# A change to a kernel

A Trainium2 kernel in Tile for eight cores. Each change is traced through the code before it is run; then its result is given, and at the end why.

## The inputs

From the reference program:

~~~python
D_MODEL = 1024
BATCH = 1
SEQ = 512
DEPTH = 2
CHUNK = 64
Q_BLOCK = 128
MEM_LEN = 256
BRANCH_D = D_MODEL // 2
N_BRANCH = 3
CONV_D = BRANCH_D
CONV_K = 31
DIFF_HEADS = 4
DIFF_DH = D_MODEL // 16
DIFF_VD = 2 * DIFF_DH
DIFF_D = DIFF_HEADS * DIFF_VD
GMLP_D = BRANCH_D
GMLP_GROUPS = 4
GMLP_GD = GMLP_D // GMLP_GROUPS
GMLP_CHUNK = 128
N_REL_BUCKETS = 32
REL_MAX_DIST = 128
XATTN_HEADS = 4
XATTN_DH = D_MODEL // 8
XATTN_D = XATTN_HEADS * XATTN_DH
D_FF = 2816
FFN_K = 3
EPS = 1e-6
NEG_INF = -1e30
COL_A = 2 * CONV_D
COL_QK = DIFF_HEADS * 2 * DIFF_DH
COL_V = DIFF_D
COL_C = 2 * GMLP_D
COL_G = N_BRANCH * D_MODEL
IN_COLS = COL_A + 2 * COL_QK + COL_V + COL_C + COL_G
SPLITS = (COL_A, COL_A + COL_QK, COL_A + 2 * COL_QK, COL_A + 2 * COL_QK + COL_V, COL_A + 2 * COL_QK + COL_V + COL_C)
kernel_name = 'hybrid_chunk_causal_encoder'
~~~

The reference program's inputs, by name, type and shape, before any split over the cores:

~~~text
x: bfloat16 [1, 512, 1024]
mem: bfloat16 [1, 256, 1024]
rel_bias: bfloat16 [32, 4]
norm_mix_g: bfloat16 [2, 1024]
w_in: bfloat16 [2, 1024, 6656]
gate_b: bfloat16 [2, 3, 1024]
conv_w: bfloat16 [2, 31, 512]
conv_b: bfloat16 [2, 512]
conv_ln_g: bfloat16 [2, 512]
conv_ln_b: bfloat16 [2, 512]
lam_q1: bfloat16 [2, 64]
lam_k1: bfloat16 [2, 64]
lam_q2: bfloat16 [2, 64]
lam_k2: bfloat16 [2, 64]
subln_g: bfloat16 [2, 128]
gmlp_ln_g: bfloat16 [2, 512]
gmlp_ln_b: bfloat16 [2, 512]
w_s: bfloat16 [2, 4, 128, 128]
b_s: bfloat16 [2, 4, 128]
w_br: bfloat16 [2, 3, 512, 1024]
w_out: bfloat16 [2, 1024, 1024]
norm_xattn_g: bfloat16 [2, 1024]
norm_mem_g: bfloat16 [2, 1024]
w_xq: bfloat16 [2, 1024, 512]
w_xkv: bfloat16 [2, 1024, 1024]
w_xo: bfloat16 [2, 512, 1024]
norm_ffn_g: bfloat16 [2, 1024]
w_up: bfloat16 [2, 1024, 5632]
ffn_conv_w: bfloat16 [2, 3, 5632]
ffn_conv_b: bfloat16 [2, 5632]
w_down: bfloat16 [2, 2816, 1024]
norm_final_g: bfloat16 [1024]
~~~

## The kernel

This version passes the check below. Parts that the changes do not touch are left out, as marked.

~~~python
import math
from contextlib import ExitStack
import numpy as np
import ml_dtypes
from concourse import mybir
import concourse.bass as bass
BF = mybir.dt.bfloat16
F32 = mybir.dt.float32
FH = mybir.dt.float16
AF = mybir.ActivationFunctionType
ALU = mybir.AluOpType
AX = mybir.AxisListType
G = [list(range(8))]
DEPTH = 2
EPS = 1e-6
# ... lines 16 to 31 left out
def kernel(tc, ins, outs):
    nc = tc.nc
    bf = ml_dtypes.bfloat16
    pid = nc.partition_id()
# ... lines 36 to 42 left out
    oh_d = nc.inline_tensor(oh[0:32].astype(bf), name="c_b")
# ... lines 44 to 47 left out
    cm_d = nc.inline_tensor(cm.astype(bf), name="c_dyn")
    wvec_d = nc.dram_tensor("wvec_scratch", [1, 640], BF)
# ... lines 50 to 66 left out
    ):
# ... lines 68 to 70 left out
        def tr_tile(shape=(128, 512), dt=FH):
            return pt.tile(list(shape), dt, name="tr")
        def bcast_load(eng, tile_ap, src_ap, n):
            eng.dma_start(out=tile_ap, in_=src_ap.unsqueeze(0).to_broadcast([n] + list(src_ap.shape)))
        xb = cp.tile([128, 512], BF, name="xb")
        nc.sync.dma_start(out=xb[0:64, :], in_=ins["x"][0][:, 0:512])
        nc.sync.dma_start(out=xb[64:128, :], in_=ins["x"][0][:, 512:1024])
        mhalf = cp.tile([128, 4], F32, name="mhalf")
        nc.gpsimd.memset(mhalf[:], -0.5)
        warm = cp.tile([128, 1], F32, name="warm")
        nc.scalar.activation(out=warm[:], in_=mhalf[:, 0:1], func=AF.Exp)
        cA = cp.tile([128, 448], BF, name="cA")
        nc.sync.dma_start(out=cA[:], in_=cA_d[:, :])
        ident, flip, id2 = cA[:, 0:128], cA[:, 128:256], cA[:, 256:320]
        def gb_load(src, nm, eng):
            t = cp.tile([128, 2, 512], BF, name=nm)
# ... lines 87 to 93 stand in the diff
        def load_win_a(l):
            w = ins["w_in"][l]
            wqk = wp.tile([128, 8, 128], BF, name="wqk")
            ld.dma_start(out=wqk[:, :, 0:64], in_=kview(w[:, bass.ds(1024 + pid * 64, 64)]))
            ld.dma_start(out=wqk[:, :, 64:128], in_=kview(w[:, bass.ds(1536 + pid * 64, 64)]))
            W["wqk"] = wqk
        def load_wv(l):
            w = ins["w_in"][l]
            wa = wp.tile([128, 8, 128], BF, name="wa")
            ld.dma_start(out=wa[:, :, 0:64], in_=kview(w[:, bass.ds(pid * 64, 64)]))
            ld.dma_start(out=wa[:, :, 64:128], in_=kview(w[:, bass.ds(512 + pid * 64, 64)]))
            W["wa"] = wa
            wv = wp.tile([128, 8, 128], BF, name="wv")
            ld.dma_start(out=wv[:], in_=kview(w[:, bass.ds(2048 + (pid // 2) * 128, 128)]))
            W["wv"] = wv
        def load_wg(l, which=(2, 0, 1)):
            w = ins["w_in"][l]
            if which[0] == 2:
                wg_ = wp.tile([128, 3, 8, 128], BF, name="wg")
                W["wg"] = wg_
            for i in which:
                ld.dma_start(out=W["wg"][:, i, :, :], in_=kview(w[:, bass.ds(3584 + 1024 * i + pid * 128, 128)]))
        def load_wc(l, which=(0, 1, 2, 3)):
            w = ins["w_in"][l]
            if which[0] == 0:
                wc_ = wp.tile([128, 8, 1024], BF, name="wc", tag="wc")
                W["wc"] = wc_
            for q in which:
                ld.dma_start(out=W["wc"][:, 2 * q:2 * q + 2, :], in_=kview(w[256 * q:256 * q + 256, 2560:3584]))
        def load_br(l, which=(2, 0, 1)):
            if which[0] == 2:
                wbr_ = wp.tile([128, 3, 4, 1024], BF, name="wbr", tag="wbr")
                W["br"] = wbr_
            wbr = W["br"]
            for i in which:
                for q in range(2):
                    ld.dma_start(out=wbr[:, i, 2 * q:2 * q + 2, :], in_=kview(ins["w_br"][l, i][256 * q:256 * q + 256, :]))
        def load_out(l):
            wout = wp.tile([128, 8, 1024], BF, name="wout")
            for q in range(4):
                ld.dma_start(out=wout[:, 2 * q:2 * q + 2, :], in_=kview(ins["w_out"][l][256 * q:256 * q + 256, :]))
            W["out"] = wout
        def load_x(l):
            wxx = wp.tile([128, 8192], BF, name="wxx", tag="wc")
            wxq = wxx[:, 0:4096].rearrange("p (k f) -> p k f", k=8)
            wxo = wxx[:, 4096:8192].rearrange("p (k f) -> p k f", k=4)
            for q in range(2):
                ld.dma_start(out=wxq[:, 4 * q:4 * q + 4, :], in_=kview(ins["w_xq"][l][512 * q:512 * q + 512, :]))
            for q in range(2):
                ld.dma_start(out=wxo[:, 2 * q:2 * q + 2, :], in_=kview(ins["w_xo"][l][256 * q:256 * q + 256, :]))
            W["x"] = (wxq, wxo)
        def load_ffn(l):
            wff = wp.tile([128, 8704], BF, name="wff", tag="wbr")
            wup = wff[:, 0:5632].rearrange("p (k f) -> p k f", k=8)
            wdn = wff[:, 5632:8704].rearrange("p (k f) -> p k f", k=3)
            for gq in range(2):
                for q in range(2):
                    ld.dma_start(out=wup[:, 4 * q:4 * q + 4, 352 * gq:352 * gq + 352],
                                 in_=kview(ins["w_up"][l][512 * q:512 * q + 512, bass.ds(2816 * gq + pid * 352, 352)]))
            ld.dma_start(out=wdn[:, 0:2, :], in_=kview(ins["w_down"][l][0:256, :]))
            ld.dma_start(out=wdn[:96, 2, :], in_=ins["w_down"][l][256:352, :])
            W["ffn"] = (wup, wdn)
# ... lines 156 to 180 stand in the diff
        nc.vector.tensor_scalar(out=id2h[:], in0=id2, scalar1=0.5, scalar2=None, op0=ALU.mult)
        glu = ap_.tile([128, 544], FH, name="glu")
        nc.gpsimd.memset(glu[:], 0.0)
        ones = cp.tile([1, 128], BF, name="ones")
        nc.gpsimd.memset(ones[:], 1.0)
        def rstd_of(src, p, n, scale, eps):
            v = tp.tile([128, 4], F32, name="rv")
            nc.vector.tensor_scalar(out=v[:p, :n], in0=src, scalar1=scale, scalar2=eps, op0=ALU.mult, op1=ALU.add)
            r = tp.tile([128, 4], F32, name="rr")
            nc.gpsimd.tensor_tensor(out=r[:p, :n], in0=v[:p, :n], in1=mhalf[:p, :n], op=ALU.pow)
            return r
        X = ap_.tile([128, 512], F32, name="X")
        nc.vector.tensor_copy(out=X[:], in_=xb[:])
        HV = (slice(0, 256), slice(256, 512))
        def add_X(ps, c):
            for q in HV:
                nc.vector.scalar_tensor_tensor(out=X[:, q], in0=ps[:, q], scalar=c, in1=X[:, q], op0=ALU.mult, op1=ALU.add)
# ... lines 198 to 218 left out
                trf = pt.tile([128, 256], F32, name="tr")
# ... lines 220 to 227 left out
        def keep_warm(rhs, n):
            ps = po.tile([128, 512], F32, name="warm_ps", tag="o_ps")
            for _ in range(n):
                nc.tensor.matmul(ps[:], lhsT=identh[:], rhs=rhs, start=True, stop=True)
        def norm_T(gt, nm):
            ss = square_sum()
            h = gained(gt)
            trf, r = transp_and_rstd(h, ss)
            rb = mm_tile()
            nc.tensor.matmul(rb[:, 0:64], lhsT=r[:, 0:1].to_broadcast([128, 128]), rhs=id2h[:], start=True, stop=True)
            rbs = tp.tile([128, 64], F32, name="rbs")
            nc.scalar.copy(out=rbs[:], in_=rb[:, 0:64])
            hs = ap_.tile([128, 512], FH, name=nm)
            for q in range(2):
                nc.vector.tensor_tensor(out=hs[:, 256 * q:256 * q + 256].rearrange("p (m t) -> p m t", m=4),
                                        in0=trf[q][:].rearrange("p (m t) -> p m t", m=4),
                                        in1=rbs[:].unsqueeze(1).to_broadcast([128, 4, 64]), op=ALU.mult)
            return hs
        def kt_of(m):
            return 4 * (m % 2) + m // 2
        def allgather(dst, src, pat="R p f -> S p R f"):
            with tc.collective(replica_groups=G, shared_outs=[dst], sems=1) as cc:
                inc = cc.remote_dma_broadcast_einops(dst, src, remote_sem=cc.sems[0], repeat=pat)
                cc.wait_inc(cc.sems[0], inc, acquire=[dst])
        def allgather_T(dst, src):
            sv = src[:].rearrange("p (m f) -> p m f", m=8)
            with tc.collective(replica_groups=G, shared_outs=[dst[:]], sems=2) as cc:
                incs = [cc.remote_dma_broadcast_einops(dst[:, 4 * q:4 * q + 4, :], sv[:, 4 * q:4 * q + 4, :], remote_sem=cc.sems[q],
                                                       repeat="R p m f -> S p m (R f)") for q in range(2)]
                for q in range(2):
                    cc.wait_inc(cc.sems[q], incs[q], acquire=[dst[:, 4 * q:4 * q + 4, :]])
        def alltoall(dst, src, pat="R p S f -> S p R f"):
# ... lines 260 to 304 stand in the diff
        nc.tensor.matmul(wv_ps[0:1, :], lhsT=tab[:, 0:1], rhs=onehot[:, 0:512], start=True, stop=True)
        nc.tensor.matmul(wv_ps2[0:1, 0:128], lhsT=tab[:, 0:1], rhs=onehot[:, 512:640], start=True, stop=True)
# ... lines 307 to 343 stand in the diff
                nc.vector.tensor_scalar(out=tok[:, 128 * a:128 * a + 128], in0=pkv[:, 128 * a:128 * a + 128], scalar1=mr[:, a:a + 1], scalar2=None, op0=ALU.mult)
            return tok
        def mem_kv_fin(l, tok):
            trk = pt.tile([128, 256], F32, name="tr")
            for a in range(2):
                nc.tensor.transpose(trk[:, 128 * a:128 * a + 128], tok[:, 128 * a:128 * a + 128], identf[:])
            nc.vector.tensor_scalar(out=tok[:], in0=tok[:], scalar1=selt[:, 1:2], scalar2=None, op0=ALU.mult)
            tk2 = tp.tile([128, 256], F32, name="tk2", tag="thT", bufs=1)
# ... lines 352 to 375 stand in the diff
            for l in range(DEPTH):
                tr = tr_tile(dt=BF)
                for g in range(4):
                    nc.tensor.transpose(tr[:, 64 * g:64 * g + 64], wsl[:, 4 * l + g, :], ident[0:64, 0:64])
                t = cp.tile([128, 4, 64], BF, name=f"wsT{l}")
                nc.vector.tensor_tensor(out=t[:], in0=tr[:, 0:256].rearrange("p (g t) -> p g t", g=4),
                                        in1=dynt[:, 0:64].unsqueeze(1).to_broadcast([128, 4, 64]), op=ALU.mult)
                wsT.append(t)
        def setup_lam():
            subg = cp.tile([128, 2], F32, name="subg")
            tr = tr_tile(dt=BF)
            nc.tensor.transpose(tr[:, 0:2], sgr[:], ident[0:2, 0:2])
            neglam = cp.tile([64, 2], F32, name="neglam")
            lp = ap_.tile([64, 4, 64], F32, name="lp", tag="xPT")
            nc.vector.tensor_tensor(out=lp[:].rearrange("p (a b) c -> p a b c", a=2), in0=lamt[:, 0:2, :, :], in1=lamt[:, 2:4, :, :], op=ALU.mult)
            ls = cp.tile([64, 4], F32, name="ls")
# ... lines 392 to 400 left out
        def load_fc():
            fcr = ap_.tile([4, 2, 2, 352], BF, name="fcr", tag="dR")
            for gq in range(2):
                nc.sync.dma_start(out=fcr[0:3, :, gq, :], in_=ins["ffn_conv_w"][:, :, bass.ds(2816 * gq + pid * 352, 352)].rearrange("l t c -> t l c"))
                nc.sync.dma_start(out=fcr[3:4, :, gq, :], in_=ins["ffn_conv_b"][:, bass.ds(2816 * gq + pid * 352, 352)].unsqueeze(0))
            return fcr
        def setup_fc(fcr):
            fc = cp.tile([128, 6, 8], F32, name="fc")
            tr = tr_tile(dt=BF)
# ... lines 410 to 432 left out
        for l in range(DEPTH):
# ... lines 434 to 443 left out
            def u_part():
                u_ps = mm_tile((128, 512))
                for g in range(4):
                    for m in range(8):
                        nc.tensor.matmul(u_ps[:, 64 * g:64 * g + 64], lhsT=wc[:, kt_of(m), 128 * g:128 * g + 128], rhs=hs[:, 64 * m:64 * m + 64],
                                         start=(m == 0), stop=(m == 7))
                u2 = ap_.tile([128, 256], F32, name="u2")
                gelu2(u_ps[:, 0:256], u2[:], (128, 256))
                return u2
            def v_mm():
                v_ps = mm_tile()
                for m in range(8):
                    nc.tensor.matmul(v_ps[:], lhsT=hT[:, m, bass.ds((pid // 2) * 128, 128)], rhs=wc[:, kt_of(m), 512:1024], start=(m == 0), stop=(m == 7))
                return v_ps
            def v_gelu(v_ps):
                v2 = tp.tile([128, 512], F32, name="v2", bufs=1)
                gelu2(v_ps[:], v2[:], (128, 512))
                return v2
            def v_norm(v2):
# ... lines 463 to 466 left out
                r = rstd_of(mv[:, 1:2], 128, 1, 1.0, 4 * EPS)
                vh = tp.tile([128, 512], F32, name="vh", bufs=1)
                nc.vector.scalar_tensor_tensor(out=vh[:], in0=v2[:], scalar=mv[:, 0:1], in1=P_glg[:, l, :], op0=ALU.subtract, op1=ALU.mult)
                vn = tp.tile([128, 512], FH, name="vn", bufs=1)
                nc.vector.scalar_tensor_tensor(out=vn[:], in0=vh[:], scalar=r[:, 0:1], in1=P_glb[:, l, :], op0=ALU.mult, op1=ALU.add)
                return vn
            if l > 0:
                u2 = u_part()
                keep_warm(hs[:], 3)
            ps = mm_tile()
            for m in range(8):
                nc.tensor.matmul(ps[:], lhsT=wqk[:, kt_of(m), :], rhs=hT[:, m, :], start=(m == 0), stop=(m == 7))
            qT = ap_.tile([64, 512], FH, name="qT")
            kT = ap_.tile([64, 512], FH, name="kT")
            nc.scalar.activation(out=qT[:], in_=ps[0:64, :], func=AF.Identity, scale=0.125)
            nc.vector.tensor_copy(out=kT[:], in_=ps[64:128, :])
# ... lines 483 to 488 stand in the diff
            prs, spss = {}, {}
            def score(i):
                n = 128 * (i + 1)
                s_ps = mm_tile()
                nc.tensor.matmul(s_ps[:, 0:n], lhsT=flip, rhs=Bt[:, 384 - 128 * i:512], start=True, stop=False)
                nc.tensor.matmul(s_ps[:, 0:n], lhsT=qT[:, 128 * i:128 * i + 128], rhs=kT[:, 0:n], start=False, stop=True)
                spss[i] = s_ps
            def soft(i):
                n = 128 * (i + 1)
                s_ps = spss[i]
                nm = tp.tile([128, 1], F32, name="nmax")
                nc.vector.tensor_reduce(out=nm[:], in_=s_ps[:, 0:n], axis=AX.X, op=ALU.max, negate=True)
                pr = tp.tile([128, n], FH, name=f"prob{i}", bufs=1)
                nc.scalar.activation(out=pr[:], in_=s_ps[:, 0:n], func=AF.Exp, bias=nm[:], accum_out=sm[:, i:i + 1])
                prs[i] = pr
            def glu_part():
                nc.vector.scalar_tensor_tensor(out=glu[0:64, 30:542], in0=tb[:], scalar=1.0, in1=ps[0:64, :], op0=ALU.add, op1=ALU.mult)
                nc.vector.tensor_copy(out=glu[64:128, 29:541], in_=glu[0:64, 30:542])
            score(3)
            soft(3)
# ... lines 509 to 524 stand in the diff
                    nc.tensor.matmul(psv[:, 128 * t:128 * t + 128], lhsT=hT[:, m, 128 * t:128 * t + 128], rhs=wv[:, kt_of(m), :],
                                     start=(m == 0), stop=(m == 7))
            V = ap_.tile([128, 4, 128], FH, name="V")
            nc.scalar.copy(out=V[:].rearrange("p a b -> p (a b)"), in_=psv[:])
            PTs = {}
            def ptr(i):
                n = 128 * (i + 1)
                tr = tr_tile()
                for j in range(i + 1):
                    nc.tensor.transpose(tr[:, 128 * j:128 * j + 128], prs[i][:, 128 * j:128 * j + 128], identh[:])
                PTi = ap_.tile([128, i + 1, 128], FH, name=f"PT{i}")
                nc.vector.tensor_copy(out=PTi[:, 0:i + 1, :].rearrange("p a b -> p (a b)"), in_=tr[:, 0:n])
                PTs[i] = PTi
            c_ps = mm_tile()
            def conv(b):
                nc.tensor.matmul(c_ps[:, 64 * b:64 * b + 64], lhsT=ones[:], rhs=cbt[:, l, :], start=True, stop=False)
# ... lines 541 to 554 left out
            o_s = ap_.tile([64, 4, 2, 128], F32, name="o_s", tag="xPT32")
            for hh in range(2):
                nc.vector.tensor_tensor(out=o_s[:, :, hh, :], in0=o_ps[64 * hh:64 * hh + 64, :, :],
                                        in1=ri[64 * hh:64 * hh + 64, :].unsqueeze(2).to_broadcast([64, 4, 128]), op=ALU.mult)
            exch(1, oR[:], o_s[:].rearrange("p i h v -> p (i h) v"))
            conv(3)
            c_s = ap_.tile([64, 4, 2, 64], FH, name="c_s")
            for hh in range(2):
# ... lines 563 to 592 stand in the diff
                ps = mm_tile()
                for m in range(8):
                    nc.tensor.matmul(ps[:], lhsT=wg[:, i, kt_of(m), :], rhs=hT[:, m, :], start=(m == 0), stop=(m == 7))
                nc.scalar.activation(out=gs[:, i, :, :].rearrange("p s t -> p (s t)"), in_=ps[:], func=AF.Tanh, scale=0.5,
                                     bias=gbias[:, 3 * l + i:3 * l + i + 1])
                exch(2 + i, gR[:, i, :, :], gs[:, i, :, :])
            def sv_part():
                sv_ps = mm_tile()
                for g in range(4):
                    nc.tensor.matmul(sv_ps[:, 64 * g:64 * g + 64], lhsT=ones[:], rhs=bsl[:, 4 * l + g, :], start=True, stop=False)
                    nc.tensor.matmul(sv_ps[:, 64 * g:64 * g + 64], lhsT=vn[:, 128 * g:128 * g + 128], rhs=wsT[l][:, g, :], start=False, stop=True)
                ycT = ap_.tile([128, 4, 64], FH, name="ycT")
                nc.vector.tensor_tensor(out=ycT[:].rearrange("p a b -> p (a b)"), in0=sv_ps[:, 0:256], in1=u2[:], op=ALU.mult)
# ... lines 606 to 612 left out
            ojk = tp.tile([64, 128], FH, name="ojk", bufs=1)
            for k in range(4):
                nc.scalar.activation(out=ojk[:], in_=od[:, k, :], func=AF.Square, accum_out=oss[:, k:k + 1])
# ... lines 616 to 622 left out
            rc = rstd_of(mv[:, 1:2], 64, 1, 1.0, EPS)
            ro = rstd_of(oss[:], 64, 4, 1.0 / 128, EPS)
            za = tp.tile([64, 512], F32, name="za", bufs=1)
            nc.vector.tensor_scalar(out=za[:], in0=cRf, scalar1=mv[:, 0:1], scalar2=rc[:64, 0:1], op0=ALU.subtract, op1=ALU.mult)
            rdg = tp.tile([64, 4, 64], F32, name="rdg", bufs=1)
# ... lines 628 to 633 stand in the diff
                for f in range(8):
                    for k in range(4):
                        nc.tensor.matmul(b_ps[:, 64 * f:64 * f + 64], lhsT=wbr[:, i, k, 128 * f:128 * f + 128], rhs=yT[:, k, :],
                                         start=(k == 0), stop=(k == 3))
                return b_ps
            def gmul(out, i, b_ps, q):
                nc.vector.scalar_tensor_tensor(out=out[:, q], in0=gR[:, i, :, :].rearrange("p r t -> p (r t)")[:, q], scalar=1.0,
                                               in1=b_ps[:, q], op0=ALU.add, op1=ALU.mult)
            ALL = slice(0, 512)
            bC = br(2, ycT)
            trz = pt.tile([128, 256], F32, name="tr")
            for k in range(4):
                nc.tensor.transpose(trz[:, 64 * k:64 * k + 64], za[:, 128 * k:128 * k + 128], identf[0:64, 0:64])
            zT = tp.tile([128, 4, 64], F32, name="zT", bufs=1)
            thT = tp.tile([128, 4, 64], F32, name="thT", bufs=1)
# ... lines 649 to 652 left out
            tr = pt.tile([128, 256], F32, name="tr")
# ... lines 654 to 661 left out
            mC = tp.tile([128, 512], F32, name="mC", bufs=1)
            gmul(mC, 2, bC, ALL)
            bB = br(1, ybT)
            mB = tp.tile([128, 512], F32, name="mB", bufs=1, tag="v2")
            gmul(mB, 1, bB, ALL)
            nc.vector.tensor_tensor(out=mC[:], in0=mC[:], in1=mB[:], op=ALU.add)
            bA = br(0, yaT)
            mA = tp.tile([128, 512], F32, name="mA", bufs=1, tag="vh")
            mT = ap_.tile([128, 8, 64], FH, name="mT")
            mTf = mT[:].rearrange("p a b -> p (a b)")
            for q in HV:
                gmul(mA, 0, bA, q)
                nc.vector.tensor_tensor(out=mTf[:, q], in0=mA[:, q], in1=mC[:, q], op=ALU.add)
            w_ps = mm_tile()
            for f in range(8):
                for h in range(2):
                    nc.tensor.matmul(w_ps[64 * h:64 * h + 64, :], lhsT=mT[:, f, :], rhs=wout[:, f, 512 * h:512 * h + 512],
# ... lines 679 to 685 stand in the diff
            keep_warm(mTf, 3)
            add_X(w_ps, 0.25)
            dbg(f"xmix{l}", X[:])
            load_ffn(l)
            if l == 0:
                load_win_a(1)
                load_wv(1)
                load_wg(1)
            wxq, wxo = W["x"]
            h2f = gained(G_x[:, l, :])
            ss = square_sum()
            trf, r = transp_and_rstd(h2f, ss)
            h2 = ap_.tile([128, 2, 512], FH, name="h2")
            for i, q in enumerate(HV):
                nc.scalar.copy(out=h2[:, 0, q], in_=trf[i][:])
                nc.vector.tensor_tensor(out=h2[:, 1, q], in0=trf[i][:], in1=h2[:, 0, q], op=ALU.subtract)
# ... lines 702 to 704 left out
            for g in range(4):
                for hl in range(2):
                    for m in range(8):
                        nc.tensor.matmul(q_ps[:, 64 * g:64 * g + 64], lhsT=wxq[:, kt_of(m), 128 * g:128 * g + 128], rhs=h2[:, hl, 64 * m:64 * m + 64],
                                         start=(m + hl == 0), stop=(m + hl == 8))
            xq = ap_.tile([128, 2, 4, 64], FH, name="xq")
            xqh = xq[:, 0].rearrange("p a b -> p (a b)")
            nc.scalar.copy(out=xqh, in_=q_ps[:, 0:256])
            nc.vector.tensor_tensor(out=xq[:, 1].rearrange("p a b -> p (a b)"), in0=q_ps[:, 0:256], in1=xqh, op=ALU.subtract)
            nm = tp.tile([128, 2], F32, name="xnm")
            xp = tp.tile([128, 2, 256], FH, name="xp", bufs=1)
            sm = tp.tile([128, 2], F32, name="xsm")
            ri = tp.tile([128, 2], F32, name="xri")
            tr = tr_tile()
            xPT = ap_.tile([128, 4, 128], FH, name="xPT")
            s_pss = []
            for j in range(2):
                s_ps = mm_tile()
                s_pss.append(s_ps)
# ... lines 724 to 730 stand in the diff
            keep_warm(xq[:].rearrange("p a b c -> p (a b c)"), 4)
            for j in range(2):
                nc.vector.reciprocal(out=ri[:, j:j + 1], in_=sm[:, j:j + 1])
                nc.vector.tensor_scalar(out=xp[:, j, :], in0=xp[:, j, :], scalar1=ri[:, j:j + 1], scalar2=None, op0=ALU.mult)
                for mt in range(2):
                    o = (2 * j + mt) * 128
                    nc.tensor.transpose(tr[:, o:o + 128], xp[:, j, 128 * mt:128 * mt + 128], identh[:])
                if j == 0:
                    nc.vector.tensor_copy(out=xPT[:, 0:2, :].rearrange("p a b -> p (a b)"), in_=tr[:, 0:256])
                else:
                    nc.scalar.copy(out=xPT[:, 2:4, :].rearrange("p a b -> p (a b)"), in_=tr[:, 256:512])
            xo_ps = mm_tile()
            xoT = ap_.tile([128, 4, 64], FH, name="xoT")
# ... lines 744 to 750 stand in the diff
            for k in range(4):
                for h in range(2):
                    nc.tensor.matmul(ps[64 * h:64 * h + 64, :], lhsT=xoT[:, k, :], rhs=wxo[:, k, 512 * h:512 * h + 512], start=(k == 0), stop=(k == 3))
            add_X(ps, 1.0)
            dbg(f"xatt{l}", X[:])
            h3 = norm_T(G_f[:, l, :], "hs3")
            keep_warm(h3[:], 6)
            hF = ap_.tile([128, 8, 512], FH, name="hT2", tag="hT")
            allgather_T(hF, h3)
            if l == 0:
                fc = setup_fc(fcr)
                hold(hF[0:1, 7, 0:8])
                load_out(1)
                load_wc(1)
            wup, wdn = W["ffn"]
            acts = []
            def conv_taps(ps, y, f, t0, t1, base):
# ... lines 768 to 770 left out
                for d in (1, 2):
                    lo = max(t0, d)
# ... lines 773 to 802 left out
            ds_ = ap_.tile([128, 8, 512], FH, name="ds_", tag="hT")
            dR = ap_.tile([128, 8, 512], FH, name="dR")
            for S0 in (0, 4):
                pss = {}
                for js in ((0, 1), (2,)):
                    for S in range(S0, S0 + 4):
# ... lines 809 to 817 left out
                        if js[0] == 2:
                            if S % 2 == 0:
                                nc.vector.tensor_copy(out=ds_[:, S, :], in_=ps[:])
                            else:
                                nc.scalar.copy(out=ds_[:, S, :], in_=ps[:])
            with tc.collective(replica_groups=G, shared_outs=[dR[:]], sems=2) as cd:
                incs = [cd.remote_dma_broadcast_einops(dR[:, :, q], ds_[:, :, q], remote_sem=cd.sems[i], rearrange="R p S f -> S p R f")
# ... lines 825 to 831 stand in the diff
            for q in HV:
                ps = mm_tile()
                for R in range(8):
                    nc.tensor.matmul(ps[:, 0:256], lhsT=identh[:], rhs=dR[:, R, q], start=(R == 0), stop=(R == 7))
                nc.vector.scalar_tensor_tensor(out=X[:, q], in0=ps[:, 0:256], scalar=0.5, in1=X[:, q], op0=ALU.mult, op1=ALU.add)
            dbg(f"xffn{l}", X[:])
            if l + 1 < DEPTH:
                hs = norm_T(G_mix[:, l + 1, :], "hs1")
                hT = ap_.tile([128, 8, 512], FH, name="hT1", tag="hT")
                allgather_T(hT, hs)
                hold(hT[0:1, 7, 0:8])
                load_br(1, (0, 1))
        ss = square_sum()
        ps_r = sumsq_rows(ss)
        r = rstd_of(ps_r[:, 0:1], 128, 1, 1.0 / 1024, EPS)
        hfin = tp.tile([128, 512], BF, name="hfin", bufs=1)
# ... lines 848 to 853 left out
~~~

## The check

Each version is built for the chip and then run in the instruction-level simulator with its race detector on. The run must end, and the outputs must be finite and agree with the reference within bounds. A version can fail by a data race, a semaphore race, a deadlock, NaN or inf, wrong values, a read of memory that it has not written, or a refusal by the build. The simulator fills memory that was never written with NaN and refuses most reads of bytes that still belong to an earlier tile. Tile gives a tile its slot at its first write; tiles of one tag take their slots in the order in which the code first writes them, while other ready work may be reordered; a deadlock over slots is found when the kernel is built.

## Change 1, to the kernel above

~~~diff
--- before.py
+++ after.py
@@ -87,7 +87,11 @@
             for h in range(2):
                 bcast_load(eng, t[64 * h:64 * h + 64, :, :], src[:, 512 * h:512 * h + 512], 64)
             return t
-        G_mix = gb_load(ins["norm_mix_g"], "G_mix", nc.sync)
+        G_mix = gb_load(ins["norm_mix_g"], "G_mix", nc.scalar)
+        tab = cp.tile([32, 1], BF, name="tab")
+        nc.scalar.dma_start(out=tab[:], in_=ins["rel_bias"][:, :])
+        onehot = ap_.tile([32, 640], BF, name="onehot", tag="gs")
+        nc.scalar.dma_start(out=onehot[:], in_=oh_d[:, :])
         W = {}
         def kview(ap):
             return ap.rearrange("(k p) f -> p k f", p=128)
@@ -156,25 +160,10 @@
         scr = cp.tile([1, 8], FH, name="scr")
         def hold(ap):
             nc.sync.dma_start(out=scr[:], in_=ap)
-        tab = cp.tile([32, 1], BF, name="tab")
-        nc.sync.dma_start(out=tab[:], in_=ins["rel_bias"][:, :])
-        onehot = ap_.tile([32, 640], BF, name="onehot", tag="gs")
-        nc.sync.dma_start(out=onehot[:], in_=oh_d[:, :])
-        mgr = cp.tile([128, 2, 8], BF, name="mgr")
-        nc.sync.dma_start(out=mgr[:], in_=ins["norm_mem_g"][:, :].rearrange("l (p k) -> p l k", k=8))
-        mkv = wp.tile([128, 10240], BF, name="mkv", tag="wbr")
-        memr = mkv[:, 0:2048].rearrange("p (a f) -> p a f", a=2)
-        wkv = mkv[:, 2048:4096].rearrange("p (l k f) -> p l k f", l=2, k=8)
-        memT = mkv[:, 4096:6144].rearrange("p (k t) -> p k t", k=8)
-        gWhi = mkv[:, 6144:8192].rearrange("p (l k f) -> p l k f", l=2, k=8)
-        gWlo = mkv[:, 8192:10240].rearrange("p (l k f) -> p l k f", l=2, k=8)
-        nc.sync.dma_start(out=memr, in_=ins["mem"][0].rearrange("(a p) f -> p a f", p=128))
-        for l in range(DEPTH):
-            nc.sync.dma_start(out=wkv[:, l, :, :], in_=ins["w_xkv"][l].rearrange("(p k) f -> p k f", k=8))
-        load_win_a(0)
         identh = cp.tile([128, 128], FH, name="identh")
         identf = cp.tile([128, 128], F32, name="identf")
         nc.vector.tensor_copy(out=identf[:], in_=ident)
+        nc.vector.tensor_copy(out=identh[:], in_=ident)
         cmbt = cp.tile([128, 128], F32, name="cmbt")
         nc.vector.tensor_copy(out=cmbt[:], in_=cA[:, 320:448])
         id2h = cp.tile([128, 64], F32, name="id2h")
@@ -260,45 +249,8 @@
             with tc.collective(replica_groups=G, shared_outs=[dst], sems=1) as cc:
                 inc = cc.remote_dma_broadcast_einops(dst, src, remote_sem=cc.sems[0], rearrange=pat)
                 cc.wait_inc(cc.sems[0], inc, acquire=[dst])
-        hs = norm_T(G_mix[:, 0, :], "hs1")
-        hT = ap_.tile([128, 8, 512], FH, name="hT1", tag="hT")
-        hold(hs[0:1, 0:8])
-        allgather_T(hT, hs)
+        load_win_a(0)
         load_wv(0)
-        dynt = cp.tile([128, 66], BF, name="dynt")
-        nc.sync.dma_start(out=dynt[:], in_=cm_d[bass.ds(pid, 1)].rearrange("o p c -> (o p) c"))
-        wl = cp.tile([32, 128], BF, name="wl")
-        nc.gpsimd.memset(wl[:], 0.0)
-        for l in range(DEPTH):
-            nc.sync.dma_start(out=wl[16 * l:16 * l + 15, :], in_=ins["conv_w"][l][0:30, :].rearrange("(a b) c -> a (b c)", b=2))
-            nc.sync.dma_start(out=wl[16 * l + 15:16 * l + 16, 0:64], in_=ins["conv_w"][l][30:31, :])
-        load_wg(0, (2,))
-        cbt = cp.tile([1, 2, 64], BF, name="cbt")
-        nc.sync.dma_start(out=cbt[:], in_=ins["conv_b"][:, :].unsqueeze(0))
-        gbr = cp.tile([6, 128], BF, name="gbr")
-        nc.sync.dma_start(out=gbr[:], in_=ins["gate_b"][:, :, bass.ds(pid * 128, 128)].rearrange("l a b -> (l a) b"))
-        load_wg(0, (0,))
-        wsl = ap_.tile([64, 8, 128], BF, name="wsl", tag="h2")
-        nc.sync.dma_start(out=wsl[:], in_=ins["w_s"][:, :, bass.ds((pid % 2) * 64, 64), :].rearrange("l g t s -> t (l g) s"))
-        bsl = cp.tile([1, 8, 64], BF, name="bsl")
-        nc.sync.dma_start(out=bsl[:], in_=ins["b_s"][:, :, bass.ds((pid % 2) * 64, 64)].rearrange("l g t -> (l g) t").unsqueeze(0))
-        load_wg(0, (1,))
-        def row_load(nm, p):
-            t = cp.tile([p, 2, 512], BF, name=nm + "_t")
-            bcast_load(nc.sync, t[:], ins[nm][:, :], p)
-            return t
-        P_glg, P_glb = row_load("gmlp_ln_g", 128), row_load("gmlp_ln_b", 128)
-        load_wc(0, (0, 1))
-        clr = cp.tile([16, 128], BF, name="clr")
-        nc.sync.dma_start(out=clr[0:8, :], in_=ins["conv_ln_g"][:, :].rearrange("l (k p) -> (l k) p", p=128))
-        nc.sync.dma_start(out=clr[8:16, :], in_=ins["conv_ln_b"][:, :].rearrange("l (k p) -> (l k) p", p=128))
-        lamt = ap_.tile([64, 4, 2, 64], BF, name="lamt", tag="hs3")
-        for i, nm in enumerate(("lam_q1", "lam_q2", "lam_k1", "lam_k2")):
-            bcast_load(nc.sync, lamt[:, i, :, :], ins[nm][:, :], 64)
-        sgr = cp.tile([2, 128], BF, name="sgr")
-        nc.sync.dma_start(out=sgr[:], in_=ins["subln_g"][:, :])
-        load_wc(0, (2, 3))
-        nc.vector.tensor_copy(out=identh[:], in_=ident)
         Bt = cp.tile([128, 512], BF, name="Bt")
         wv_ps = mm_tile()
         wv_ps2 = mm_tile()
@@ -307,37 +259,90 @@
         wvec = ap_.tile([1, 640], BF, name="wvec", tag="act2")
         nc.vector.tensor_copy(out=wvec[:, 0:512], in_=wv_ps[0:1, :])
         nc.vector.tensor_copy(out=wvec[:, 512:640], in_=wv_ps2[0:1, 0:128])
+        nc.sync.dma_start(out=wvec_d[:, :], in_=wvec[:])
+        hs = norm_T(G_mix[:, 0, :], "hs1")
+        nc.sync.dma_start(out=Bt[:], in_=bass.AP(wvec_d, 0, [[1, 128], [1, 512]]))
+        hT = ap_.tile([128, 8, 512], FH, name="hT1", tag="hT")
+        hold(hs[0:1, 0:8])
+        keep_warm(hs[:], 6)
+        allgather_T(hT, hs)
+        dynt = cp.tile([128, 66], BF, name="dynt")
+        nc.sync.dma_start(out=dynt[:], in_=cm_d[bass.ds(pid, 1)].rearrange("o p c -> (o p) c"))
+        wl = cp.tile([32, 128], BF, name="wl")
+        nc.gpsimd.memset(wl[:], 0.0)
+        for l in range(DEPTH):
+            nc.sync.dma_start(out=wl[16 * l:16 * l + 15, :], in_=ins["conv_w"][l][0:30, :].rearrange("(a b) c -> a (b c)", b=2))
+            nc.sync.dma_start(out=wl[16 * l + 15:16 * l + 16, 0:64], in_=ins["conv_w"][l][30:31, :])
+        nc.gpsimd.memset(Bt[64:128, 448:512], -1e30)
+        cbt = cp.tile([1, 2, 64], BF, name="cbt")
+        nc.sync.dma_start(out=cbt[:], in_=ins["conv_b"][:, :].unsqueeze(0))
+        gbr = cp.tile([6, 128], BF, name="gbr")
+        nc.sync.dma_start(out=gbr[:], in_=ins["gate_b"][:, :, bass.ds(pid * 128, 128)].rearrange("l a b -> (l a) b"))
+        load_wc(0)
+        def row_load(nm, p):
+            t = cp.tile([p, 2, 512], BF, name=nm + "_t")
+            bcast_load(nc.sync, t[:], ins[nm][:, :], p)
+            return t
+        P_glg, P_glb = row_load("gmlp_ln_g", 128), row_load("gmlp_ln_b", 128)
+        load_wg(0, (2,))
+        wsl = ap_.tile([64, 8, 128], BF, name="wsl", tag="h2")
+        nc.sync.dma_start(out=wsl[:], in_=ins["w_s"][:, :, bass.ds((pid % 2) * 64, 64), :].rearrange("l g t s -> t (l g) s"))
+        bsl = cp.tile([1, 8, 64], BF, name="bsl")
+        nc.sync.dma_start(out=bsl[:], in_=ins["b_s"][:, :, bass.ds((pid % 2) * 64, 64)].rearrange("l g t -> (l g) t").unsqueeze(0))
+        lamt = ap_.tile([64, 4, 2, 64], BF, name="lamt", tag="hs3")
+        for i, nm in enumerate(("lam_q1", "lam_q2", "lam_k1", "lam_k2")):
+            bcast_load(nc.sync, lamt[:, i, :, :], ins[nm][:, :], 64)
+        sgr = cp.tile([2, 128], BF, name="sgr")
+        nc.sync.dma_start(out=sgr[:], in_=ins["subln_g"][:, :])
+        load_wg(0, (0, 1))
+        clr = cp.tile([16, 128], BF, name="clr")
+        nc.sync.dma_start(out=clr[0:8, :], in_=ins["conv_ln_g"][:, :].rearrange("l (k p) -> (l k) p", p=128))
+        nc.sync.dma_start(out=clr[8:16, :], in_=ins["conv_ln_b"][:, :].rearrange("l (k p) -> (l k) p", p=128))
+        M = {}
+        def load_mem():
+            M["mgr"] = cp.tile([128, 2, 8], BF, name="mgr")
+            nc.sync.dma_start(out=M["mgr"][:], in_=ins["norm_mem_g"][:, :].rearrange("l (p k) -> p l k", k=8))
+            memr_ = ap_.tile([128, 2, 1024], BF, name="memr", tag="dR")
+            M["memr"] = memr_[:]
+            m0 = ap_.tile([128, 4096], BF, name="mem0", tag="kvR0")
+            m1 = ap_.tile([128, 4096], BF, name="mem1", tag="kvR1")
+            M["wkv"] = m0[:, 0:2048].rearrange("p (l k f) -> p l k f", l=2, k=8)
+            M["T"] = m1[:, 0:2048].rearrange("p (k t) -> p k t", k=8)
+            M["hi"] = [m[:, 2048:3072].rearrange("p (k f) -> p k f", k=8) for m in (m0, m1)]
+            M["lo"] = [m[:, 3072:4096].rearrange("p (k f) -> p k f", k=8) for m in (m0, m1)]
+            nc.sync.dma_start(out=M["memr"], in_=ins["mem"][0].rearrange("(a p) f -> p a f", p=128))
+            for l in range(DEPTH):
+                nc.sync.dma_start(out=M["wkv"][:, l, :, :], in_=ins["w_xkv"][l].rearrange("(p k) f -> p k f", k=8))
         mg = cp.tile([128, 16], F32, name="mg")
-        nc.vector.tensor_copy(out=mg[:], in_=mgr[:].rearrange("p l k -> p (l k)"))
-        mss = tp.tile([128, 2], F32, name="mss")
-        mjunk = tp.tile([128, 1024], BF, name="mjunk", bufs=1, tag="v2")
-        for a in range(2):
-            nc.scalar.activation(out=mjunk[:], in_=memr[:, a, :], func=AF.Square, accum_out=mss[:, a:a + 1])
         mr = cp.tile([128, 2], F32, name="mr")
-        mrr = rstd_of(mss[:], 128, 2, 1.0 / 1024, EPS)
-        nc.vector.tensor_copy(out=mr[:], in_=mrr[:, 0:2])
-        for q in range(2):
-            tr = pt.tile([128, 1024], BF, name="tr")
-            for i in range(4):
-                for a in range(2):
-                    nc.tensor.transpose(tr[:, 256 * i + 128 * a:256 * i + 128 * a + 128], memr[:, a, 4 * q + i::8], ident)
-            nc.vector.tensor_copy(out=memT[:, 4 * q:4 * q + 4, :].rearrange("p k t -> p (k t)"), in_=tr[:])
-        nc.gpsimd.dma_start(out=wvec_d[:, :], in_=wvec[:])
-        nc.gpsimd.dma_start(out=Bt[:], in_=bass.AP(wvec_d, 0, [[1, 128], [1, 512]]))
-        nc.gpsimd.memset(Bt[64:128, 448:512], -1e30)
+        def mem_T():
+            memr = M["memr"]
+            nc.vector.tensor_copy(out=mg[:], in_=M["mgr"][:].rearrange("p l k -> p (l k)"))
+            mss = tp.tile([128, 2], F32, name="mss")
+            mjunk = tp.tile([128, 1024], BF, name="mjunk", bufs=1, tag="mC")
+            for a in range(2):
+                nc.scalar.activation(out=mjunk[:], in_=memr[:, a, :], func=AF.Square, accum_out=mss[:, a:a + 1])
+            mrr = rstd_of(mss[:], 128, 2, 1.0 / 1024, EPS)
+            for q in range(2):
+                tr = pt.tile([128, 1024], BF, name="tr")
+                for i in range(4):
+                    for a in range(2):
+                        nc.tensor.transpose(tr[:, 256 * i + 128 * a:256 * i + 128 * a + 128], memr[:, a, 4 * q + i::8], ident)
+                nc.vector.tensor_copy(out=M["T"][:, 4 * q:4 * q + 4, :].rearrange("p k t -> p (k t)"), in_=tr[:])
+            nc.vector.tensor_copy(out=mr[:], in_=mrr[:, 0:2])
         kvs = ap_.tile([128, 2, 512], FH, name="kvs")
         selt = cp.tile([128, 2], F32, name="selt")
         def mem_w(l):
             for k in range(8):
-                nc.scalar.activation(out=gWhi[:, l, k, :], in_=wkv[:, l, k, :], func=AF.Copy, scale=mg[:, 8 * l + k:8 * l + k + 1])
-                nc.vector.scalar_tensor_tensor(out=gWlo[:, l, k, :], in0=wkv[:, l, k, :], scalar=mg[:, 8 * l + k:8 * l + k + 1],
-                                               in1=gWhi[:, l, k, :], op0=ALU.mult, op1=ALU.subtract)
+                nc.scalar.activation(out=M["hi"][l][:, k, :], in_=M["wkv"][:, l, k, :], func=AF.Copy, scale=mg[:, 8 * l + k:8 * l + k + 1])
+                nc.vector.scalar_tensor_tensor(out=M["lo"][l][:, k, :], in0=M["wkv"][:, l, k, :], scalar=mg[:, 8 * l + k:8 * l + k + 1],
+                                               in1=M["hi"][l][:, k, :], op0=ALU.mult, op1=ALU.subtract)
         def mem_kv_mm(l):
             pkv = mm_tile()
             for a in range(2):
-                for hl, gw in enumerate((gWhi, gWlo)):
+                for hl, gw in enumerate((M["hi"][l], M["lo"][l])):
                     for k in range(8):
-                        nc.tensor.matmul(pkv[:, 128 * a:128 * a + 128], lhsT=memT[:, k, 128 * a:128 * a + 128], rhs=gw[:, l, k, :],
+                        nc.tensor.matmul(pkv[:, 128 * a:128 * a + 128], lhsT=M["T"][:, k, 128 * a:128 * a + 128], rhs=gw[:, k, :],
                                          start=(hl + k == 0), stop=(hl + k == 8))
             tok = tp.tile([128, 256], F32, name="tok", tag="zT", bufs=1)
             for a in range(2):
@@ -352,24 +357,22 @@
             nc.vector.scalar_tensor_tensor(out=tk2[:], in0=trk[:], scalar=selt[:, 0:1], in1=tok[:], op0=ALU.mult, op1=ALU.add)
             nc.vector.tensor_copy(out=kvs[:, l, 0:256], in_=tk2[:])
             nc.vector.tensor_tensor(out=kvs[:, l, 256:512], in0=tk2[:], in1=kvs[:, l, 0:256], op=ALU.subtract)
-        mem_w(0)
-        tok0 = mem_kv_mm(0)
-        tr = tr_tile(dt=BF)
-        nc.tensor.transpose(tr[:, 0:32], wl[:], ident[0:32, 0:32])
         wcol = cp.tile([128, 32], BF, name="wcol")
-        nc.vector.tensor_scalar(out=wcol[:], in0=tr[:, 0:32], scalar1=0.5, scalar2=None, op0=ALU.mult)
+        def setup_wcol():
+            tr = tr_tile(dt=BF)
+            nc.tensor.transpose(tr[:, 0:32], wl[:], ident[0:32, 0:32])
+            nc.vector.tensor_scalar(out=wcol[:], in0=tr[:, 0:32], scalar1=0.5, scalar2=None, op0=ALU.mult)
         diag = []
         def make_diag(l):
             d = cp.tile([128, 16, 64], BF, name=f"diag{l}")
             nc.gpsimd.tensor_tensor(out=d[:], in0=id2.unsqueeze(1).to_broadcast([128, 16, 64]),
                                     in1=wcol[:, 16 * l:16 * l + 16].unsqueeze(2).to_broadcast([128, 16, 64]), op=ALU.mult)
             diag.append(d)
-        make_diag(0)
         gbias = cp.tile([128, 6], F32, name="gbias")
-        tr = tr_tile(dt=BF)
-        nc.tensor.transpose(tr[:, 0:6], gbr[:], ident[0:6, 0:6])
-        nc.vector.tensor_scalar(out=gbias[:], in0=tr[:, 0:6], scalar1=0.5, scalar2=None, op0=ALU.mult)
-        kvR = ap_.tile([128, 2, 8, 512], FH, name="kvR")
+        def setup_gbias():
+            tr = tr_tile(dt=BF)
+            nc.tensor.transpose(tr[:, 0:6], gbr[:], ident[0:6, 0:6])
+            nc.vector.tensor_scalar(out=gbias[:], in0=tr[:, 0:6], scalar1=0.5, scalar2=None, op0=ALU.mult)
         wsT, fc, subg, neglam = [], None, None, None
         g_x = [None] * DEPTH
         def setup_ws():
@@ -483,6 +486,10 @@
             ps = mm_tile()
             for m in range(8):
                 nc.tensor.matmul(ps[:], lhsT=wa[:, kt_of(m), :], rhs=hT[:, m, :], start=(m == 0), stop=(m == 7))
+            if l == 0:
+                setup_wcol()
+                make_diag(0)
+                setup_gbias()
             tb = tp.tile([64, 512], F32, name="tb", bufs=1)
             nc.scalar.activation(out=tb[:], in_=ps[64:128, :], func=AF.Tanh, scale=0.5)
             sm = tp.tile([128, 4], F32, name="psum_")
@@ -509,16 +516,14 @@
             glu_part()
             score(2)
             soft(2)
-            if l > 0:
-                v_ps = v_mm()
+            v_ps = v_mm()
             score(1)
             soft(1)
             score(0)
             soft(0)
             ri = tp.tile([128, 4], F32, name="rinv")
             nc.vector.reciprocal(out=ri[:], in_=sm[:])
-            if l > 0:
-                v2 = v_gelu(v_ps)
+            v2 = v_gelu(v_ps)
             psv = mm_tile()
             for t in range(4):
                 for m in range(8):
@@ -563,30 +568,17 @@
                 nc.scalar.copy(out=c_s[:, :, hh, :], in_=c_ps[64 * hh:64 * hh + 64, 0:256].rearrange("p (b c) -> p b c", b=4))
             exch(0, cR[:], c_s[:].rearrange("p b h c -> p (b h) c"))
             if l == 0:
+                hold(c_s[0:1, 0, 0, 0:8])
+                load_mem()
+                load_br(0, (2,))
+                u2 = u_part()
                 nc.vector.tensor_copy(out=selt[:], in_=dynt[:, 64:66])
-                mem_kv_fin(0, tok0)
-                mem_w(1)
-                tok1 = mem_kv_mm(1)
                 setup_ws()
                 subg, neglam = setup_lam()
-                mem_kv_fin(1, tok1)
                 clc = cp.tile([128, 16], F32, name="clc")
                 tr = tr_tile(dt=BF)
                 nc.tensor.transpose(tr[:, 0:16], clr[:], ident[0:16, 0:16])
                 nc.vector.tensor_copy(out=clc[:], in_=tr[:, 0:16])
-                G_x = gb_load(ins["norm_xattn_g"], "G_x", nc.sync)
-                G_f = gb_load(ins["norm_ffn_g"], "G_f", nc.sync)
-                fcr = load_fc()
-                g_fin = cp.tile([128, 512], BF, name="g_fin")
-                for h in range(2):
-                    bcast_load(nc.sync, g_fin[64 * h:64 * h + 64, :], ins["norm_final_g"][512 * h:512 * h + 512], 64)
-                load_br(0)
-                load_out(0)
-                make_diag(1)
-                u2 = u_part()
-                v_ps = v_mm()
-                v2 = v_gelu(v_ps)
-                load_x(0)
             vn = v_norm(v2)
             gs = ap_.tile([128, 3, 8, 64], FH, name="gs")
             def gate(i):
@@ -628,6 +620,25 @@
             nc.vector.tensor_tensor(out=rdg[:], in0=identf[0:64, 0:64].unsqueeze(1).to_broadcast([64, 4, 64]),
                                     in1=ro[:64, 0:4].unsqueeze(2).to_broadcast([64, 4, 64]), op=ALU.mult)
             gate(1)
+            if l == 0:
+                hold(gs[0:1, 0, 0, 0:8])
+                load_br(0, (1,))
+                hold(gs[0:1, 1, 0, 0:8])
+                load_br(0, (0,))
+                load_out(0)
+                G_x = gb_load(ins["norm_xattn_g"], "G_x", nc.sync)
+                load_x(0)
+                mem_w(0)
+                mem_T()
+                tok = mem_kv_mm(0)
+                make_diag(1)
+                mem_w(1)
+                mem_kv_fin(0, tok)
+                fcr = load_fc()
+                G_f = gb_load(ins["norm_ffn_g"], "G_f", nc.sync)
+                g_fin = cp.tile([128, 512], BF, name="g_fin")
+                for h in range(2):
+                    bcast_load(nc.sync, g_fin[64 * h:64 * h + 64, :], ins["norm_final_g"][512 * h:512 * h + 512], 64)
             wbr, wout = W["br"], W["out"]
             def br(i, yT):
                 b_ps = mm_tile()
@@ -679,7 +690,8 @@
                                      start=(f == 0), stop=(f == 7))
             wcol_stack.close()
             dbg(f"gate{l}", gR[:].rearrange("p a r t -> p (a r) t"))
-            allgather(kvR[:, l, :, :], kvs[:, l, :])
+            kvR = ap_.tile([128, 8, 512], FH, name=f"kvR{l}")
+            allgather(kvR[:], kvs[:, l, :])
             if l > 0:
                 hold(gR[0:1, 1, 0, 0:8])
                 load_x(l)
@@ -724,7 +736,7 @@
                 for t, (a, b) in enumerate(((0, 0), (0, 1), (1, 0))):
                     for hh in range(2):
                         nc.tensor.matmul(s_ps[64 * hh:64 * hh + 64, 0:256], lhsT=xq[:, a, 2 * j + hh, :],
-                                         rhs=kvR[:, l, 2 * j + hh, 256 * b:256 * b + 256], start=(t == 0), stop=(t == 2))
+                                         rhs=kvR[:, 2 * j + hh, 256 * b:256 * b + 256], start=(t == 0), stop=(t == 2))
                 nc.vector.tensor_reduce(out=nm[:, j:j + 1], in_=s_ps[:, 0:256], axis=AX.X, op=ALU.max, negate=True)
                 nc.vector.tensor_scalar(out=nm[:, j:j + 1], in0=nm[:, j:j + 1], scalar1=rs[:], scalar2=None, op0=ALU.mult)
                 nc.scalar.activation(out=xp[:, j, :], in_=s_ps[:, 0:256], func=AF.Exp, scale=rs[:], bias=nm[:, j:j + 1], accum_out=sm[:, j:j + 1])
@@ -744,7 +756,7 @@
             for hd in range(4):
                 j, hh = hd // 2, hd % 2
                 for mt in range(2):
-                    nc.tensor.matmul(xo_ps[:, 64 * hd:64 * hd + 64], lhsT=kvR[:, l, 4 + hd, 128 * mt:128 * mt + 128],
+                    nc.tensor.matmul(xo_ps[:, 64 * hd:64 * hd + 64], lhsT=kvR[:, 4 + hd, 128 * mt:128 * mt + 128],
                                      rhs=xPT[:, 2 * j + mt, 64 * hh:64 * hh + 64], start=(mt == 0), stop=(mt == 1))
             nc.scalar.copy(out=xoT[:].rearrange("p a b -> p (a b)"), in_=xo_ps[:, 0:256])
             ps = mm_tile()
@@ -825,7 +837,11 @@
                         for i, q in enumerate(HV)]
                 for i, q in enumerate(HV):
                     cd.wait_inc(cd.sems[i], incs[i], acquire=[dR[:, :, q]])
-            keep_warm(ds_[:, 7, :], 10)
+            if l == 0:
+                tok = mem_kv_mm(1)
+                mem_kv_fin(1, tok)
+            else:
+                keep_warm(ds_[:, 7, :], 10)
             if l == 0:
                 hold(dR[0:1, 7, 0:8])
                 load_br(1, (2,))
~~~

### Trace

1. Diff, in order.
- Hunk 1: `G_mix` load goes to the `nc.scalar` queue; `tab` and `onehot` (tag "gs") also load there.
- Hunk 2: `mgr`, `mkv` (tag "wbr") and their loads leave; `identh` is copied from `ident` earlier.
- Hunk 3: `load_win_a(0)` and `load_wv(0)` now stand here; norm, allgather and small loads leave.
- Hunk 4: `wvec_d` write, `norm_T`, `Bt` read, allgather and small loads are re-added in a new order. `load_mem` creates `memr` (tag "dR"), `mem0` (tag "kvR0"), `mem1` (tag "kvR1"). `mem_T` is a function holding the writes of `mg` and `mr`.
- Hunk 5: `wcol` and `gbias` setup become functions; the double `kvR` leaves.
- Hunk 6: `setup_wcol`, `make_diag(0)`, `setup_gbias` are called after the `wa` matmuls.
- Hunk 7: `v_mm` and `v_gelu` run in both layers.
- Hunk 8: the l == 0 block gains `load_mem`, `load_br(0, (2,))`, `u_part`, and loses the memory work.
- Hunk 9: after `gate(1)`: `load_br`, `load_out`, `G_x`, `load_x`, then `mem_w(0)`, `mem_T()`, `mem_kv_mm(0)`, `make_diag(1)`, `mem_w(1)`, `mem_kv_fin(0, tok)`, `load_fc`, `G_f`, `g_fin`.
- Hunks 10-12: `kvR` becomes one tile per layer, indexed without `l`.
- Hunk 13: `mem_kv_mm(1)` and `mem_kv_fin(1, tok)` replace `keep_warm` in layer 0.

2. Hunks 1-2. `onehot` is [32, 640], tag "gs"; its reader is the pair of `wv_ps` matmuls, traced ahead of the loop, while the next "gs" tile is `gs` in layer 0. The order of first writes is onehot, then gs. `identh` is written by `nc.vector.tensor_copy(out=identh[:], in_=ident)`, which precedes `keep_warm(hs[:], 6)`, whose `lhsT=identh[:]` reads it. Nothing is left unwritten there.

3. Does the `wvec_d` round trip keep its order? The write is `nc.sync.dma_start(out=wvec_d[:, :], in_=wvec[:])` and the read is `nc.sync.dma_start(out=Bt[:], in_=bass.AP(wvec_d, 0, [[1, 128], [1, 512]]))`. The Trainium skill's DMA page says that two DMAs on one queue are not ordered and that the completion semaphore must be waited for. Both access patterns name the same tensor `wvec_d`, and overlapping accesses are what Tile's dependency history orders. The largest index read is 127 + 511 = 638, inside 640. The build's treatment of a DRAM tensor is not printed, so a small doubt remains, no more. The later `nc.gpsimd.memset(Bt[64:128, 448:512], -1e30)` overlaps `Bt`'s DMA in the same tile and is ordered after it.

4. Do `wcol`, `gbias` and `diag` get written before use? `setup_wcol()` reads `wl`, filled earlier; `make_diag(0)` reads `wcol` right after; `setup_gbias()` reads `gbr`. The first reader of `gbias` is `gate`, below. The index `diag[1]` comes from `make_diag(1)` in hunk 9, before layer 1. These close on the call order.

5. Hunk 8: `W["br"]` is created by `load_br(0, (2,))` because `which[0] == 2`; the later calls with (1,) and (0,) write `wbr[:, 1]` and `wbr[:, 0]` of that tile, before `wbr, wout = W["br"], W["out"]`. `u2` and `v2` are defined before `sv_part` and `v_norm(v2)`. The hold on `gs[0:1, 1, 0, 0:8]` follows `gate(1)`; the call for index 0 is in left-out lines.

6. Slots. `mem0` is 4096 × 2 = 8192 bytes; `kvR0` is 8 × 512 × 2 = 8192 bytes, so the tag does not grow. `mem0` holds `wkv` in 0:2048, hi[0] in 2048:3072, lo[0] in 3072:4096; its last reader is `mem_w(1)` (through `M["wkv"]`) or `mem_kv_mm(0)`, both traced before `allgather(kvR[:], kvs[:, l, :])` in layer 0. `mem1` holds T, hi[1], lo[1]; its last reader is `mem_kv_mm(1)` after the FFN of layer 0, and `kvR1` is first written in layer 1. The "dR" order is memr, fcr, dR: `mem_T` reads memr before `load_fc` writes fcr, and `setup_fc(fcr)` reads it before dR. `mjunk` (tag "mC") is 1024 × 2 = 2048 bytes, the size of `mC`. `tok` (tag "zT") is consumed by `mem_kv_fin` before `zT` is written. No cycle appears.

7. Hunk 9, read by read. `mem_w(0)` comes first:
`nc.scalar.activation(out=M["hi"][l][:, k, :], in_=M["wkv"][:, l, k, :], func=AF.Copy, scale=mg[:, 8 * l + k:8 * l + k + 1])`.
At l = 0, k = 0 it reads `mg[:, 0:1]`; at k = 4, `mg[:, 4:5]`; at k = 7, `mg[:, 7:8]`. `M["wkv"]` was loaded in `load_mem`. Who wrote `mg`? After the change `mg = cp.tile([128, 16], F32, name="mg")` is only the declaration, and the write is
`nc.vector.tensor_copy(out=mg[:], in_=M["mgr"][:].rearrange("p l k -> p (l k)"))`,
inside `mem_T()`. The calls are printed as `mem_w(0)` and then `mem_T()`. In the version before, that copy stood at top level, ahead of `mem_w(0)`.

8. Could another line close it? `mem_T` has one printed call, in hunk 9, after `mem_w(0)`. The removed line in hunk 4 was the only other printed write of `mg`. The parts left out are untouched by the change, and the earlier version wrote `mg` itself in this copy. Could the scheduler place the copy first? Tracing order makes the 8 activations and 8 vector operations of `mem_w(0)` readers before a writer, a write-after-read; the copy must follow them. A tile also gets its slot at its first write, and `mg` has had none when it is read. The failure therefore does not depend on schedule.

9. What would the bytes be? `mg` stays unwritten, so the scales of hi[0] and lo[0] are uninitialised, filled with NaN. If the read itself were let through, `pkv`, `kvs[:, 0]` and then `kvR` would turn NaN in layer 0. `mem_w(1)` comes after `mem_T()` and reads good `mg[:, 8:16]`.

10. Remaining places. `mr` is written at the end of `mem_T`, before `mem_kv_mm(0)` reads `mr[:, a:a + 1]`. `M["T"]` is written by `mem_T` before the matmuls. `selt` is copied in hunk 8, before `mem_kv_fin(0, tok)`. `kvs[:, 1]` is written by `mem_kv_fin(1, tok)` before layer 1's allgather.

11. Ranking: the read of `mg` ahead of its only write is certain on every schedule and on every core. The `wvec_d` order in step 3 is a weak possibility. The forecast is a failure by reading never-written memory; NaN on the way is the next most likely label, and a build refusal for a tile without a slot comes after it.

Verdict before the run: it reads memory that it has not written, or goes out of bounds (chance of passing: 4 in 100).

### Result

The version read memory that it had not written, or went out of bounds.

~~~text
concourse.bass_interp.WorkerFailure: Worker process crashed during simulation: 1 (exit code 1), 2 (exit code 1), 3 (exit code 1), 4 (exit code 1), 5 (exit code 1), 7 (exit code 1), 8 (exit code 1)
Worker 1 raised RuntimeError: Attempt to read data for sbuf tensor mg_257 (id: 48) accessed memory that's uninitialized
(The other workers' errors are in this exception's `raised`, and on stderr.)
~~~

## Trying a fix

Step 7 found this fault: `mg_257` in the message is the tile `mg`, which `mem_w(0)` reads as `scale` before `mem_T()` makes its only write. The repair must put that write first; exchanging the two calls does so and leaves the deferred memory work in place.

~~~diff
--- before.py
+++ after.py
@@ -629,6 +629,6 @@
                 G_x = gb_load(ins["norm_xattn_g"], "G_x", nc.sync)
                 load_x(0)
+                mem_T()
                 mem_w(0)
-                mem_T()
                 tok = mem_kv_mm(0)
                 make_diag(1)
~~~

With `mem_T()` first, `mg` is written before all 16 operations of `mem_w(0)` read it. `mem_T()` needs only loaded tiles and `ident`, so it does not depend on `mem_w(0)`. No tile or byte is added, and `memr` is still read before `fcr` takes its tag. What remains is a second fault that the early stop hid, such as in the new slot sharing of `kvR0` and `kvR1` or in the left-out gate calls; the printed orders make that unlikely. Chance of passing: 85 in 100.

The patched version passed the check.

The run confirms that with `mem_T()` first the whole changed kernel passes; the patched version was not run on a chip, and no hunk was tested alone. The patch cures the fault. It gives up only the tracing of `mem_w(0)` ahead of the rest of `mem_T()`. The forecast's "needs only loaded tiles and `ident`" is false: `rstd_of` inside `mem_T()` also reads `mhalf`, filled by a memset.

## Why change 1 failed

The rule is Tile's: it takes dependencies in the order the code issues accesses, so a later write cannot feed an earlier read and must wait for it. Before the change the copy into `mg` stood at top level, ahead of `mem_w(0)`.

A chip would be harmed too (not run). The Trainium skill's page on ScalarE says that ACTIVATE computes `func(scale * in + bias)`. Left-over SBUF bytes would therefore scale `M["hi"][0]` and, through the vector operation, `M["lo"][0]`, and go on into `pkv` and layer 0's `kvs`.

The trace in hindsight. The forecast was right. Steps 7 and 8 decided it: the first asks who writes `mg` before `mem_w(0)` reads it, and the second finds one printed call of `mem_T`, placed later.

Step 3 left the `wvec_d` round trip resting on unprinted builder behaviour. The patched version issues the same write and read and passed, which settles that doubt for the simulator only. Step 11's lesser alternative, a refusal for a tile without a slot, is also settled: the build went through and the simulator reported the read. Step 5 relied on left-out lines for the gate call of index 0; the patched version keeps that hold and passed. Step 9's NaN path was not run. Step 1 is wrong in one detail without weight: the l == 0 block of hunk 8 does not gain `u_part`; it already had `u2 = u_part()`, and the change moves that call up.

To carry over. When top-level setup code is moved into functions that are called later, list every tile that each function writes and check that the call comes before the first call that reads it; a tile declared at the old place, as `mg` is, still holds nothing.
